# A change to a kernel

A Trainium2 kernel in raw Bass. Each change is traced through the code before it is run; then its result is given, and at the end why.

## The inputs

From the reference program:

~~~python
D_MODEL = 1024
BATCH = 1
SEQ = 512
DEPTH = 2
DEC_BATCH = 8
DEC_SEQ = 4
PAST_LEN = 2048
PAGE_SIZE = 128
N_MIXERS = 2
N_NSA = (DEPTH + 1) // 2
N_GDN = DEPTH // 2
MEM_LEN = 256
HEAD_DIM = 64
NSA_HEADS = 12
NSA_KV_HEADS = 2
NSA_GROUP = NSA_HEADS // NSA_KV_HEADS
NSA_WIDTH = NSA_HEADS * HEAD_DIM
NSA_KV_COLS = NSA_KV_HEADS * HEAD_DIM
CMP_STRIDE = 16
CMP_BLOCK = 2 * CMP_STRIDE
CMP_HIDDEN = 128
SLC_BLOCK = 64
SLC_TOPN = 16
WINDOW = 512
SLC_QBLOCK = 64
WIN_QBLOCK = 128
GDN_HEADS = 6
GDN_DK = 128
GDN_DV = 128
GDN_WIDTH = GDN_HEADS * GDN_DV
GDN_CONV = 4
GDN_CONV_CH = 2 * GDN_HEADS * GDN_DK + GDN_HEADS * GDN_DV
GDN_CHUNK = 64
XA_HEADS = 4
XA_DIM = 64
XA_WIDTH = XA_HEADS * XA_DIM
MIX_WIDTH = NSA_WIDTH + XA_WIDTH
NSA_MIX_IN = NSA_WIDTH + 6 * NSA_KV_COLS + 3 * NSA_HEADS
NSA_IN = NSA_MIX_IN + XA_WIDTH
GDN_MIX_IN = GDN_CONV_CH + GDN_WIDTH + 2 * GDN_HEADS
GDN_IN = GDN_MIX_IN + XA_WIDTH
D_FF = 4 * D_MODEL
NORM_EPS = 1e-6
L2_EPS = 1e-6
NEG_INF = -1e30
~~~

The reference program's inputs, by name, type and shape:

~~~text
x_prompt: float32 [1, 512, 1024]
x_sample: float32 [8, 4, 1024]
mem_prompt: float32 [1, 256, 1024]
cache_nsa_kv: float32 [160, 128, 1, 4, 2, 64]
cache_nsa_win: float32 [8, 1, 512, 2, 2, 64]
state_gdn_s: float32 [8, 1, 6, 128, 128]
state_gdn_conv: float32 [8, 1, 3, 2304]
cache_mem_kv: float32 [8, 2, 256, 2, 4, 64]
page_table: int32 [8, 16]
norm_mix_g: float32 [2, 1024]
norm_mem_g: float32 [2, 1024]
w_mem_kv: float32 [2, 1024, 512]
nsa_w_in: float32 [1, 1024, 1828]
cmp_pe_k: float32 [1, 32, 64]
cmp_w1_k: float32 [1, 32, 64, 128]
cmp_w2_k: float32 [1, 128, 64]
cmp_pe_v: float32 [1, 32, 64]
cmp_w1_v: float32 [1, 32, 64, 128]
cmp_w2_v: float32 [1, 128, 64]
gdn_w_in: float32 [1, 1024, 3340]
gdn_conv_w: float32 [1, 4, 2304]
gdn_a_log: float32 [1, 6]
gdn_dt_bias: float32 [1, 6]
gdn_norm_g: float32 [1, 128]
w_out: float32 [2, 1024, 1024]
norm_ffn_g: float32 [2, 1024]
w_up: float32 [2, 1024, 4096]
w_down: float32 [2, 4096, 1024]
final_norm_g: float32 [1024]
~~~

## The kernel

This version passes the check below. Parts that the changes do not touch are left out, as marked.

~~~python
from contextlib import ExitStack
import numpy as np
import concourse.bass as bass
from concourse import mybir
F32 = mybir.dt.float32
I32 = mybir.dt.int32
ALU = mybir.AluOpType
ACT = mybir.ActivationFunctionType
AX = mybir.AxisListType
P = 128
D = 1024
KT = D // P
TP, NS, DT = 512, 8, 4
# ... lines 14 to 17 left out
NKV, NG, HD = 2, 6, 64
# ... lines 19 to 39 left out
        self.at, self.size = {}, 0
# ... lines 41 to 47 left out
PROMPT_T = Table(("dist", TP), ("cdist", 4, NCP), ("cvis", 4), ("slope", 12), ("q_scale", NG))
# ... lines 49 to 80 left out
def build(nc, x_in, mem_in, w_in, common_in, prompt_in, sample_in, gdn_in, pages_in, win_in, mcache_in, conv_in,
          state_in, table_in, y_out, kv_out, win_out, conv_out_p, conv_out_s, state_out_p, state_out_s, mem_out):
    with ExitStack() as ctx:
        sem = lambda name: ctx.enter_context(nc.semaphore(name))
# ... lines 85 to 87 left out
        psum = ctx.enter_context(nc.psum_tensor("psum", [P, 8, 512], F32))
        bank = lambda b: psum[:, b, :]
        both = lambda j: psum[:, 2 * j:2 * j + 2, 0:HALF]
# ... lines 91 to 93 left out
        _, C = top.table(COMMON)
# ... lines 95 to 106 left out
        mixT = hT
# ... lines 108 to 141 left out
        CX = NKV * TP // 16 + 2
# ... lines 143 to 147 left out
        s_sb = [a.take(4, TP) for _ in range(2)] + [None]
# ... lines 149 to 151 left out
        prompt_ap, PT = a.table(PROMPT_T)
        s_sb[2] = a.take(4, TP)
        scp = [a.take(2, 32) for _ in range(3)]
        ptp = [a.take(4, P) for _ in range(3)]
        ptc = a.take(2, P, rows=NCP)
        stp = a.take(3, 24)
# ... lines 158 to 282 left out
        pt_done, pt_ready, po_done, prompt_done = map(sem, ("pt_done", "pt_ready", "po_done", "prompt_done"))
# ... lines 284 to 362 left out
        def _(sp):
# ... lines 364 to 392 left out
            def sequence(s):
# ... lines 394 to 397 left out
                if s == 1:
                    sp.wait_ge(prompt_done, 24)
# ... lines 400 to 490 left out
        PAIR = ((0, 3), (1, 3), (0, 2), (1, 2), (0, 1), (1, 1), (0, 0), (1, 0))
        unit = lambda n: (2 * (n // 8) + PAIR[n % 8][0], PAIR[n % 8][1])
        groups = lambda n: sum(unit(m)[1] + 2 for m in range(n))
# ... lines 494 to 526 left out
            last.then_inc(first_read, 1)
        def compressed_first(pe):
            pe.wait_ge(hid_ready, 1)
            for kv in range(NKV):
                pe.matmul(bank(7)[64 * kv:64 * kv + 64, 0:NCB], C["w2"][:, 0, :], chid[:, 0, 0:NCB, kv],
                          start=True, stop=True)
            for kv in range(NKV):
                last = pe.matmul(bank(7)[0:NCB, P + 64 * kv:P + 64 * kv + 64], chid[:, 1, 0:NCB, kv], C["w2"][:, 1, :],
                                 start=True, stop=True)
            last.then_inc(kvc_done, 1)
        def chunks_of_prompt(dve):
            tiles_out(dve, "nsa_in", CV)
            for kind in range(2):
                for kv in range(NKV):
                    src_ = proj[64 * kv:64 * kv + 64, CK + kind, 0:TP].rearrange("p (c l two) -> p two l c", two=2, l=8)
                    for two in range(2):
                        dve.tensor_copy(xtp[64 * two:64 * two + 64, kind, :, 32 * kv:32 * kv + 32], src_[:, two, :, :])
                last = dve.tensor_copy(xtp[:, kind, :, 64:66],
                                       C["pe"][:, kind, :].rearrange("p (half l) -> p l half", half=2))
            last.then_inc(xtp_ready, 1)
        def block_sums_of_prompt(dve, own):
            dve.wait_ge(pab_ready, 1)
            own(dve.tensor_tensor(pebias, pab[:, :, 0, 64], pab[:, :, 1, 65], ALU.add))
            for kind in range(2):
                part = pab[:, kind, :, 0:64].rearrange("p h (k c) -> p h k c", k=2)
                dve.tensor_tensor(phid[:, kind, :, 0:NCP], part[:, 0, :, 0:NCP], part[:, 1, :, 1:NCP + 1], ALU.add)\
                    .then_inc(psum_ready, 1)
        def pe_nsa_prompt(pe):
            mm = pe.matmul
            pe.wait_ge(mix_mem, 5)
            pe.wait_ge(act_out, 1)
            tiles_out(pe, "nsa_in", 2 * NSA_U - 1)
            compress_prompt(pe)
            for j in range(4):
                pe.transpose(bank(0)[:, 48 * j:48 * j + 36], proj[0:36, GT, P * j:P * (j + 1)], ident[0:36, 0:36])
            pe.transpose(bank(0)[0:TS, 192:228], proj[0:36, GT, TP:TT_], ident[0:36, 0:36])
            for br, tile in enumerate((SV, WV)):
                for j in range(4):
                    last = pe.transpose(bank(1 + br)[:, P * j:P * (j + 1)], proj[:, tile, P * j:P * (j + 1)], ident)
            last.then_inc(pe_step, 1)
            compress_first(pe, 0)
            pe.wait_ge(phid_ready, 2)
            for kv in range(NKV):
                mm(bank(6)[64 * kv:64 * kv + 64, 0:NCP], C["w2"][:, 0, :], phid[:, 0, kv, 0:NCP], start=True, stop=True)
            for kv in range(NKV):
                last = mm(bank(5)[0:NCP, 64 * kv:64 * kv + 64], phid[:, 1, kv, 0:NCP], C["w2"][:, 1, :],
                          start=True, stop=True)
            last.then_inc(pe_step, 1)
            compress_first(pe, 1)
            pe.wait_ge(pkv_ready, 1)
            pe.wait_ge(kcp_zeroed, 1)
            pe.wait_ge(vg_ready, 1)
            def scores(n):
                g, qt = unit(n)
                pe.wait_ge(qs_ready, g + 1)
                nk = P * (qt + 1)
                for br, tile in enumerate((SK, WK)):
                    for kv in range(NKV):
                        r = slice(64 * kv, 64 * kv + 64)
                        if n:
                            pe.wait_ge(ps_read, 5 * (n - 1) + 2 * br + kv + 1)
                        last = mm(bank(2 * br + kv)[:, 0:nk], qs[g % 3][r, P * qt:P * (qt + 1)], proj[r, tile, 0:nk],
                                  start=True, stop=True)
                        last.then_inc(ps_done, 1)
                if n:
                    pe.wait_ge(ps_read, 5 * n)
                mm(bank(4)[:, 0:2 * NCP], qs[g % 3][:, P * qt:P * (qt + 1)], kcp, start=True, stop=True)\
                    .then_inc(ps_done, 1)
            def values(n):
                g, qt = unit(n)
                pe.wait_ge(pp_ready, n + 1)
                def turn(q):
                    pt = bank(5 + (groups(n) + q) % 2)
                    if groups(n) + q > 1:
                        pe.wait_ge(pt_ready, groups(n) + q - 1)
                    if q <= qt:
                        for r in range(4):
                            last = pe.transpose(pt[:, P * r:P * (r + 1)], s_sb[n % 3][:, r, P * q:P * (q + 1)], ident)
                    else:
                        for kv in range(NKV):
# ... lines 607 to 621 stand in the diff
                                mm(o[kv], vn[:, br, q, 64 * kv:64 * kv + 64], ptp[(groups(n) + q) % 3][:, 2 * br + kv, :],
                                   start=q == br == 0, stop=False)
                    else:
                        for kv in range(NKV):
                            last = mm(o[kv], vcp[:, 64 * kv:64 * kv + 64], ptc[:, kv, :], start=False, stop=True)
                last.then_inc(po_done, 1)
            scores(0)
            compressed_first(pe)
            scores(1)
            scores(2)
            for n in range(24):
                values(n)
        def act_nsa_prompt(act, own):
            f = act.activation
            act.wait_ge(pe_step, VG_DONE)
            f(gnat, view(bank(0)[:, 0:192], 4, 48)[:, :, 0:36], ACT.Sigmoid)
            f(gsamp, bank(0)[0:TS, 192:228], ACT.Sigmoid)
            for br in range(2):
                last = f(vn[:, br, :, :].rearrange("p j c -> p (j c)"), bank(1 + br), ACT.Copy)
            last.then_inc(vg_ready, 1)
            for kind in range(2):
                act.wait_ge(psum_ready, kind + 1)
                f(phid[:, kind, :, 0:NCP], phid[:, kind, :, 0:NCP], ACT.Silu, bias=pebias[:, kind:kind + 1])\
                    .then_inc(phid_ready, 1)
            first_halves(act, 0)
            act.wait_ge(pe_step, PKV_DONE)
            act.wait_ge(kcp_zeroed, 1)
            for kv in range(NKV):
                r = slice(64 * kv, 64 * kv + 64)
                f(kcp[r, kv, :], bank(6)[r, 0:NCP], ACT.Copy)
            f(vcp, bank(5)[0:NCP, 0:P], ACT.Copy).then_inc(pkv_ready, 1)
            def queries(g):
                if g >= 3:
                    act.wait_ge(ps_done, 5 * scored(g - 3))
                if g == 0:
                    act.wait_ge(in_prompt_t, 16)
                f(qs[g % 3], proj[:, Q0 + g, 0:TP], ACT.Copy, scale=PT["q_scale"][:, g:g + 1]).then_inc(qs_ready, 1)
            def exps(n, rows):
                nk, st = P * (unit(n)[1] + 1), stp[:, n % 3, :]
                for r in rows:
                    act.wait_ge(ps_read, 5 * n + r + 1)
                    f(s_sb[n % 3][:, r, 0:nk], s_sb[n % 3][:, r, 0:nk], ACT.Exp, bias=st[:, r:r + 1], scale=-1.0,
                      accum_out=st[:, 8 + r:9 + r])
                for kv in range(NKV if 3 in rows else 0):
                    act.wait_ge(ps_read, 5 * n + 5)
                    last = f(scp[n % 3][:, kv, 0:NCP], scp[n % 3][:, kv, 0:NCP], ACT.Exp, bias=st[:, 4 + kv:5 + kv], scale=-1.0,
                             accum_out=st[:, 12 + kv:13 + kv])
                if 3 in rows:
                    last.then_inc(pexp_ready, 1)
            def turned(n, q):
                pt = bank(5 + (groups(n) + q) % 2)
                act.wait_ge(pt_done, groups(n) + q + 1)
                if q <= unit(n)[1]:
                    f(ptp[(groups(n) + q) % 3].rearrange("p r q -> p (r q)"), pt, ACT.Copy).then_inc(pt_ready, 1)
                else:
                    f(ptc.rearrange("p r q -> p (r q)"), pt[0:NCP, 0:2 * P], ACT.Copy).then_inc(pt_ready, 1)
            queries(0)
            first_halves(act, 1)
            hidden_units(act, 0)
            act.wait_ge(hid_ready, 1)
            for g in (1, 2):
                queries(g)
            exps(0, range(4))
            compressed_out(act, 0, bank(7))
            exps(1, range(4))
            for n in range(24):
                qt = unit(n)[1]
                for q in range(qt + 2):
                    turned(n, q)
                    if q == 1 and n in (4, 6, 12):
                        queries({4: 3, 6: 4, 12: 5}[n])
                if n < 22:
                    exps(n + 2, range(4))
        def dve_nsa_prompt(dve, own):
            tt, ts, stt = dve.tensor_tensor, dve.tensor_scalar, dve.scalar_tensor_tensor
            dve.wait_ge(in_prompt_t, 16)
            dve.wait_ge(vg_ready, 1)
            def biased(n):
                g, qt = unit(n)
                nk, st, s, sc = P * (qt + 1), stp[:, n % 3, :], s_sb[n % 3], scp[n % 3]
                if n >= 3:
                    dve.wait_ge(pt_done, groups(n - 2))
                slope = lambda kv: PT["slope"][:, 6 * kv + g:6 * kv + g + 1]
                for r in range(4):
                    dve.wait_ge(ps_done, 5 * n + r + 1)
                    dve.tensor_tensor_reduce(s[:, r, 0:nk], bank(r)[:, 0:nk], PT["dist"][:, TP - nk:TP], slope(r % 2),
                                             -NEG, ALU.add, ALU.min, st[:, r:r + 1]).then_inc(ps_read, 1)
                dve.wait_ge(ps_done, 5 * n + 5)
                for kv in range(NKV):
                    last = dve.tensor_tensor_reduce(sc[:, kv, 0:NCP], bank(4)[:, NCP * kv:NCP * (kv + 1)],
                                                    PT["cdist"][:, qt, :], slope(kv), -NEG, ALU.add, ALU.min,
                                                    st[:, 4 + kv:5 + kv])
                last.then_inc(ps_read, 1)
            def scaled(n):
                g, qt = unit(n)
                nk, st, s, sc = P * (qt + 1), stp[:, n % 3, :], s_sb[n % 3], scp[n % 3]
                dve.wait_ge(pexp_ready, n + 1)
                own(dve.reciprocal(st[:, 16:22], st[:, 8:14]))
                own(tt(st[:, 16:22], st[:, 16:22], gnat[:, qt, 6 * g:6 * g + 6], ALU.mult))
                own(ts(st[:, 20:22], st[:, 20:22], PT["cvis"][:, qt:qt + 1], None, ALU.mult))
                tt(s[:, :, 0:nk], s[:, :, 0:nk], bcast(st[:, 16:20], P, 4, nk), ALU.mult)
                tt(sc[:, :, 0:NCP], sc[:, :, 0:NCP], bcast(st[:, 20:22], P, 2, NCP), ALU.mult)\
                    .then_inc(pp_ready, 1)
# ... lines 725 to 731 stand in the diff
            biased(2)
# ... lines 733 to 741 stand in the diff
            def compress(s, kind, products):
                if (kind, products[0]) == (0, "both"):
                    pe.wait_ge(in_cmp[s % 2], 16 * NPAGE * (s // 2 + 1))
                    pe.wait_ge(wab_ready, 1)
                    pe.wait_ge(kvc_ready, s)
                if (kind, products[0]) == (1, "both"):
                    pe.wait_ge(vnew_ready, s)
                    if s > 1:
                        pe.wait_ge(seq_done, s - 1)
                for product in products:
                    if product == "even":
                        pe.wait_ge(diff_ready, 2 * (s - 1) + kind + 1)
                    to = bank(6 + kind)[:, P * ORDER[product]:P * (ORDER[product] + 1)]
                    for lp in range(8):
                        at = 8 * kind + lp
                        w = dict(both=wab[kind][:, lp, :], even=w1[kind][:, lp, :], odd=w1[kind][:, 8 + lp, :])[product]
                        x = dict(both=page_cmp[s % 2][:, :, 16 * at + 8:16 * at + 16],
                                 even=page_cmp[s % 2][:, :, 16 * at:16 * at + 8], odd=step[:, :, at, :])[product]
                        last = mm(to, w, x, start=lp == 0, stop=lp == 7)
                if products[-1] == "odd":
                    last.then_inc((key_done, w1_used)[kind], 1)
            def compressed(s):
                pe.wait_ge(hid_ready, s + 1)
                for kv in range(NKV):
                    mm(bank(6)[64 * kv:64 * kv + 64, 0:NCB], C["w2"][:, 0, :], chid[:, 0, 0:NCB, kv],
                       start=True, stop=True)
                for kv in range(NKV):
                    last = mm(bank(6)[0:NCB, P + 64 * kv:P + 64 * kv + 64], chid[:, 1, 0:NCB, kv], C["w2"][:, 1, :],
                              start=True, stop=True)
                last.then_inc(kvc_done, 1)
            def turn_output(s):
                pe.wait_ge(osb_ready, s + 1)
                to = bank(7)[:, 320:320 + ROWS]
                mm(to, osb[:, 0, :], ST["pair"], start=True, stop=False)
                mm(to, osb[:, 1, :], ST["pair"], start=False, stop=False)
                return mm(to, osb[ROWS:P, 2, :], ST["pair"][ROWS:P, :], start=False, stop=True)
            def new_rows(s):
                pe.wait_ge(qb_ready, s + 1)
                pe.wait_ge(hsum_ready, 2 * (s + 1))
                for br in range(2):
                    pe.transpose(bank(7)[0:DT, P * br:P * (br + 1)], vst[:, br, :], ident)
                if s:
                    turn_output(s - 1)
                mm(bank(7)[0:ROWS, 256:292], ST["pick"][0:TS, s, :], gsamp, start=True, stop=True)
                mm(bank(7)[ROWS:P, 256:292], ST["pick"][0:TS, s, :], gsamp, start=True, stop=True)\
                    .then_inc(vnew_done, 1)
            def scores(s):
                pe.wait_ge(kvc_ready, s + 1)
                pe.wait_ge(in_pages[s % 2], 16 * (NPAGE + 1) * (s // 2 + 1))
                if s:
                    pe.wait_ge(spt_ready, 4 * s)
                pg, kn = page_kv[s % 2], slice(TP + DT * s, TP + DT * (s + 1))
                q = qb[:, 0:ROWS]
                mm(bank(5)[0:ROWS, 16:16 + NCB], q, kc[:, s % 2, 0:NCB], start=True, stop=True)
                for half in range(2):
                    mm(bank(4)[ROWS * half:ROWS * (half + 1), 0:WIN // 2], q,
                       wcache[s % 2][:, WIN // 2 * half:WIN // 2 * (half + 1)], start=True, stop=True)
                mm(bank(5)[:, 0:2 * DT], qb, proj[:, SK:WK + 1:WK - SK, kn], start=True, stop=True).then_inc(sc_done, 1)
                for b in range(2):
                    for half in range(2):
                        j = 8 * half + 4 * b
                        last = mm(bank(b)[ROWS * half:ROWS * (half + 1), :], q, pg[:, j:j + 4, 0:P], start=True, stop=True)
                last.then_inc(sc_done, 1)
            def importance(s):
                pe.wait_ge(cp_ready, s + 1)
                same = ST["same"][0:ROWS, :]
                mm(bank(2)[:, 0:129], same, low[:, S_CMP - 1:S_CMP + P], start=True, stop=True)
                mm(bank(2)[:, 129:193], same, low[:, S_CMP:S_CMP + 64], start=True, stop=True)\
                    .then_inc(imp_done, 1)
            i64 = ident[0:ROWS, 0:ROWS]
            def turn_window(s):
                pe.wait_ge(wexp_ready, s + 1)
                for j in range(2):
                    pe.transpose(bank(4)[:, 256 + P * j:256 + P * (j + 1)], ssc[:, S_WIN + P * j:S_WIN + P * (j + 1)], ident)
                pe.transpose(bank(4)[0:DT, P:P + ROWS], low[:, S_WNEW:S_WNEW + DT], i64).then_inc(spt_done, 1)
            o_slc, o_win = [[bank(3)[ROWS * i:ROWS * (i + 1), P * b:P * (b + 1)] for i in range(2)] for b in range(2)]
            o_cmp = bank(3)[ROWS:P, 2 * P:3 * P]
            def window_values(s):
                pe.wait_ge(spt_ready, 4 * s + 1)
                pe.wait_ge(osb_ready, s)
# ... lines 822 to 847 left out
            pe.wait_ge(prompt_done, 24)
# ... lines 849 to 889 left out
        def act_nsa_sample(act, own):
            f = act.activation
            def output(s):
                act.wait_ge(so_done, s + 1)
                act.wait_ge(os_ready, s + 1)
                if s:
                    act.wait_ge(vnew_done, s + 1)
                for b in range(2):
                    f(osb[:, b, :], bank(3)[:, P * b:P * (b + 1)], ACT.Copy, scale=osc[:, b:b + 1])
                f(osb[ROWS:P, 2, :], bank(3)[ROWS:P, 2 * P:3 * P], ACT.Copy, scale=gr[ROWS:P, 2:3]).then_inc(osb_ready, 1)
# ... lines 900 to 902 left out
            for s in range(NS):
# ... lines 904 to 934 left out
                output(s)
                if s < NS - 1:
                    compressed_out(act, s + 1, bank(6))
        def dve_nsa_sample(dve, own, before_last):
# ... lines 939 to 943 left out
            def queries(s):
# ... lines 945 to 947 left out
                for kv in range(NKV):
# ... lines 949 to 971 left out
            def output(s):
                for kv in range(NKV):
                    r = slice(64 * kv, 64 * kv + 64)
                    last = dve.tensor_copy(mixT[r, 0:NG, TP + DT * s:TP + DT * (s + 1)],
                                           bank(7)[r, 320 + 32 * kv:344 + 32 * kv].rearrange("p (g t) -> p g t", g=NG))
                last.then_inc(seq_done, 1)
# ... lines 978 to 989 left out
            for s in range(NS):
# ... lines 991 to 1007 left out
                if s:
                    output(s - 1)
# ... lines 1010 to 1040 left out
            output(NS - 1)
# ... lines 1042 to 1314 left out
        def act_gdn(act, own):
            f = act.activation
            n = [Inverse(), Inverse()]
            def output_squares(ci):
# ... lines 1319 to 1321 left out
                f(view(osq[:, 0:GH * R], GH, R), mixT[:, 0:GH, cols], ACT.Square).then_inc(cn_sq, 1)
            act.wait_ge(bexp_ready, 1)
            for ci, (R, cols, squares, merges) in enumerate(CHUNKS):
# ... lines 1325 to 1353 left out
                if R == P:
# ... lines 1355 to 1357 left out
                    for x in range(2):
                        act.wait_ge(oc_done, 2 * ci + x + 1)
                        out(x, mixT[:, :, cols], BB, P).then_inc(oc_ready, 1)
# ... lines 1361 to 1374 left out
                f(mixT[:, 0:GH, cols], view(bank(5)[:, 0:GH * TS], GH, TS), ACT.Copy).then_inc(oc_ready, 1)
# ... lines 1376 to 1415 left out
        def dve_gdn(dve, own, before_last, after_last):
# ... lines 1417 to 1419 left out
            for ci, (R, cols, squares, merges) in enumerate(CHUNKS):
# ... lines 1421 to 1516 left out
                for h in range(GH):
# ... lines 1518 to 1522 left out
                    x = mixT[:, h, 0:TP]
# ... lines 1524 to 1526 left out
                    if h == GH - 1:
                        x = mixT[:, 0:GH, TP:TT_]
# ... lines 1529 to 1542 left out
        def _(pe):
# ... lines 1544 to 1629 left out
            def out(name, ts, pr, xq, after=lambda g, place: None):
                mixed = lambda t: mixT[:, t, :] if t < 6 else pr[:, xq + t - 6, :]
# ... lines 1632 to 1673 left out
            def memory_attention(l):
# ... lines 1675 to 1677 left out
                def scores(qt):
                    if qt == 0:
# ... lines 1680 to 1685 left out
                    else:
                        pe.wait_ge(xpt_ready, 5 * l + qt)
                    for hp in range(2):
                        for hh in range(2):
                            last = mm(bank(4 + hh)[:, MEM * hp:MEM * (hp + 1)],
                                      pr[64 * hh:64 * hh + 64, xq + hp, P * qt:P * (qt + 1)],
# ... lines 1692 to 1992 left out
        def _(dve):
# ... lines 1994 to 2075 left out
            mixed_pairs = mixT.rearrange("p (k two) t -> p k two t", two=2)[:, 0:3]
# ... lines 2077 to 2181 left out
            def memory_attention(l):
# ... lines 2183 to 2194 left out
                unit = lambda n: ((4 if n < 4 else 1), b["stat"][:, n % 2, :])
                def maxima(n):
                    heads, st = unit(n)
                    dve.wait_ge(xm_ready, 5 * l + n + 1)
                    own(dve.tensor_reduce(st[:, 0:heads], banks(4, 2).rearrange("p (r c) -> p r c", r=4)
                                          if n < 4 else bank(4)[:, 0:MEM], AX.X, ALU.max))
                    ts(st[:, 0:heads], st[:, 0:heads], -HD ** -0.5, None, ALU.mult).then_inc(xmax_ready, 1)
                def scaled(n):
                    heads, st = unit(n)
                    dve.wait_ge(xs_ready, 5 * l + n + 1)
                    own(dve.reciprocal(st[:, 8:8 + heads], st[:, 4:4 + heads]))
                    sm = b["sm"][n % 2][:, 0:heads, :]
                    tt(sm, sm, bcast(st[:, 8:8 + heads], P, heads, MEM), ALU.mult).then_inc(xp_ready, 1)
                def output(n):
                    dve.wait_ge(xo_done, 5 * l + n + 1)
                    if n < 4:
                        dve.tensor_copy(pr[:, xq:xq + 2, P * n:P * (n + 1)], view(bank(6)[:, 0:2 * P], 2, P))\
                           .then_inc(mix_mem, 1)
                    else:
                        for hh in range(2):
                            r = slice(64 * hh, 64 * hh + 64)
                            o = bank(6)[r, 0:P].rearrange("p (h s c) -> p h s c", h=2, s=NS)
                            last = dve.tensor_copy(
                                pr[r, xq:xq + 2, TP:TT_].rearrange("p h (s t) -> p h s t", s=NS),
                                o[:, :, :, 4 * hh:4 * hh + DT])
                        last.then_inc(mix_mem, 1)
                return queries, maxima, scaled, output
            def gdn_in():
                for t in (ban, gcn, egt, kr2):
                    dve.memset(t, 0.0)
                queries, maxima, scaled, output = memory_attention(1)
# ... lines 2226 to 2242 left out
                def late(g):
                    if 2 <= g <= 5:
                        output(g - 2)
                    if 1 <= g <= 5:
                        scaled(g - 1)
                    if g == 12:
                        lengths_dve(dve, own)
                def after(g):
# ... lines 2251 to 2259 left out
                    if g == 6:
                        output(4)
# ... lines 2262 to 2269 left out
            def nsa_in():
                queries, maxima, scaled, output = memory_attention(0)
# ... lines 2272 to 2274 left out
                def late(g):
                    if 2 <= g <= 5:
                        output(g - 2)
                    if 1 <= g <= 5:
                        scaled(g - 1)
                def after(g):
# ... lines 2281 to 2283 left out
                    if g == 6:
                        output(4)
# ... lines 2286 to 2304 left out
            def before_out0():
                dve.wait_ge(prompt_done, 24)
# ... lines 2307 to 2331 left out
def constants():
# ... lines 2333 to 2346 left out
    c["slope"] = np.tile(slopes, (P, 1))
    c["q_scale"] = (f(-HD ** -0.5) / slopes).reshape(NKV, NG).repeat(HD, 0)
    row = ar(ROWS)
    kv, g, t = row // 32, row % 32 // 4, row % 4
# ... lines 2351 to 2389 left out
def kernel(**inputs):
# ... lines 2391 to 2412 left out
    heads = lambda x: x.reshape(-1, NKV, NG, HD).transpose(0, 2, 1, 3).reshape(x.shape[0], -1)
    gates = w[:, 1536:1572].reshape(D, NKV, NG, 3)[..., [1, 2, 0]].transpose(0, 2, 3, 1).reshape(D, 36)
# ... lines 2415 to 2423 left out
    kv = a["cache_nsa_kv"][:, :, 0]
    ck = kv[:, :, 0:2].reshape(NPHYS, 4, 2, 8, 2, 2, NKV, HD).transpose(0, 4, 7, 5, 3, 2, 1, 6).reshape(NPHYS, P, 256)
# ... lines 2426 to 2452 left out
    kvr = o["kv"].transpose(2, 1, 0).reshape(TT_, 6, NKV, HD)
    wk = o["win_o"][:, :, 0:512].transpose(0, 2, 1)
    wv = o["win_o"][:, :, 512:].reshape(NS, P, 4, P).transpose(0, 2, 1, 3).reshape(NS, WIN, P)
    old = np.stack([wk, wv], 2).reshape(NS, WIN, 2, NKV, HD)
    new = kvr[TP:, 4:6].reshape(NS, DT, 2, NKV, HD)
# ... lines 2458 to 2460 left out
    res = (y[:TP][None], y[TP:].reshape(NS, DT, D), kvr[:TP, 0:4][None, :, None], kvr[TP:, 0:4].reshape(NS, DT, 1, 4, NKV, HD),
# ... lines 2462 to 2467 left out
~~~

## The check

Each version is built for the chip and then run in the instruction-level simulator with its race detector on. The run must end, and the outputs must be finite and agree with the reference within bounds. A version can fail by a data race, a semaphore race, a deadlock, NaN or inf, wrong values, a read of memory that it has not written, or a refusal by the build. The simulator fills memory that was never written with NaN and refuses most reads of bytes that still belong to an earlier tile.

## Change 1, to the kernel above

~~~diff
--- before.py
+++ after.py
@@ -607,15 +607,16 @@
                             last = pe.transpose(pt[0:NCP, P * kv:P * (kv + 1)], scp[n % 3][:, kv, 0:NCP], ident)
                     last.then_inc(pt_done, 1)
                 turn(0)
-                if n:
-                    pe.wait_ge(prompt_done, n)
+                if n > 1:
+                    pe.wait_ge(prompt_done, n - 1)
+                at = P * (n % 2)
                 for q in range(qt + 2):
                     if q <= qt:
                         turn(q + 1)
                     if q == qt and n < 21:
                         scores(n + 3)
                     pe.wait_ge(pt_ready, groups(n) + q + 1)
-                    o = [bank(7)[64 * kv:64 * kv + 64, 0:P] for kv in range(NKV)]
+                    o = [bank(7)[64 * kv:64 * kv + 64, at:at + P] for kv in range(NKV)]
                     if q <= qt:
                         for br in range(2):
                             for kv in range(NKV):
@@ -725,7 +726,8 @@
             def output(n):
                 dve.wait_ge(po_done, n + 1)
                 g, qt = unit(n)
-                dve.tensor_copy(mixT[:, g, P * qt:P * (qt + 1)], bank(7)[:, 0:P]).then_inc(prompt_done, 1)
+                dve.tensor_copy(mixT[:, g, P * qt:P * (qt + 1)], bank(7)[:, P * (n % 2):P * (n % 2) + P])\
+                    .then_inc(prompt_done, 1)
             biased(0)
             biased(1)
             scaled(0)
@@ -733,9 +735,9 @@
             for n in range(24):
                 if n < 23:
                     scaled(n + 1)
-                output(n)
                 if n < 21:
                     biased(n + 3)
+                output(n)
         def pe_nsa_sample(pe):
             mm = pe.matmul
             w1 = [view(ring[kind], 16, P) for kind in range(2)]
~~~

### Trace

1. Hunks in order.
 - PE `values(n)`: the wait goes from `prompt_done >= n` (n>0) to `prompt_done >= n - 1` (n>1). A new `at = P * (n % 2)` moves the outputs `o` in bank 7 from columns 0:128 to `at:at + P`.
 - DVE `output(n)`: the copy into `mixT` reads bank 7 columns 0:128 or 128:256 by parity.
 - DVE loop: `output(n)` moves behind `biased(n + 3)`.

2. Shapes and operands. Even n uses fp32 columns 0:128, odd n 128:256, so both halves lie in the one 2 KiB bank 7 of 512 columns. Both `o[kv]` span partitions 0:128 between them, which is all four quadrants. PE writing PSUM and DVE copying from PSUM are legal, and writer and reader compute the same parity.

3. Does the moved `output` make a cycle? At iteration n DVE runs `scaled(n+1)`, `biased(n+3)`, `output(n)`.
 - `biased(n+3)` needs `ps_done` up to 5(n+3)+5, from `scores(n+3)`, issued in `values(n)` at q == qt. It also needs `pt_done >= groups(n+1)`, the last turn of unit n, issued just before those scores.
 - `values(n)` reaches that point with `pp_ready >= n+1` (`scaled(n)`, DVE iteration n-1) and `prompt_done >= n-1` (`output(n-2)`, iteration n-2).
 - `scores(n+3)` needs `ps_read` up to 5(n+3), from `biased(n+2)`, iteration n-1.
 - n=0: `scores(3)` needs `ps_read` 15, from the preamble's `biased(2)`. n=20: `scores(23)` needs 115, from `biased(22)` in iteration 19.
 - On ACT, `exps(n+1)` comes before `turned(n, ·)` and needs `biased(n+1)`, already past.
 No cycle, so no deadlock from these lines.

4. Does unit n overwrite the half still being read from n-2? For n=2 the wait is `prompt_done >= 1`, so `output(0)` has completed; for n=23 it is 22, so `output(21)` has. Same-column reuse is therefore ordered.

5. Does `start` damage the neighbouring half? `start=q==br==0` is true only at q=0, br=0. By the Trainium skill's PSUM page a first matmul clears the written bits over the whole bank in its quadrants, but leaves the data. Unit n-1's matmuls precede it in PE program order, and no later one of them accumulates. Sums stay right.

6. Is the earlier tenant of bank 7 gone? `compressed_first` uses columns from 0 and from 128; ACT's `compressed_out(act, 0, bank(7))` reads them. ACT issues that ahead of `turned(0, 0)`, whose `pt_ready` increment the first value matmul waits for. ACT is FIFO, so the new odd half, first written in unit 1, is later still. That access holds. The body of `compressed_out` is left out.

7. Can PE write one half while DVE reads the other? Take n=1, qt=3. The `prompt_done` wait is skipped. Before the first matmul into columns 128:256 PE waits for:
 - `pp_ready >= 2`, from `scaled(1)`, which is DVE iteration 0 before `biased(3)` and before `output(0)`;
 - `pt_ready` 4 and 5 for the turns, then 6, all from ACT. ACT needs `exps(2)` first, hence `ps_read` 15, from `biased(2)`.
 None of these follows `output(0)`, which sits behind all of `biased(3)` and reads columns 0:128 after `po_done >= 1`. Even `scores(4)`, at q=3, only requires `ps_read` through 20, the end of `biased(3)`, still ahead of `output(0)`.

8. The same at a middle trip. For n=10, `prompt_done >= 9` proves `output(8)`; `output(9)` is unordered with unit 10's matmuls. At n=23, 22 proves `output(21)`, leaving `output(22)` open. The old `prompt_done >= n` was the line that ordered this pair. DVE's `biased(n+2)`, four reductions over up to 512 columns plus two small ones, now lies before the read and makes it later.

9. Does disjoint columns make that harmless? The PSUM page says a TensorE write and a VectorE read in one bank and quadrant collide even at disjoint columns, and that guarding must be by bank × quadrant. Here all four quadrants are shared, so this is a PSUM bank conflict with no ordering semaphore.

10. The rest. After the loop, `prompt_done` still reaches 24 only after `output(23)`, so the waits for 24 in `sp`, `pe_nsa_sample` and `before_out0` still cover the `mixT` writes. `biased(n+3)` does not touch bank 7 or `mixT`, so the swap moves no other data.

11. Weighing. Values, slots and progress hold. The one fault is the unordered PE write against DVE read in bank 7, from unit 1 on. Some schedules may keep the two apart, since PE first waits for a transpose and an ACT copy, but no semaphore does. The forecast is a reported PSUM bank conflict; the remaining doubt is whether the detector judges by bank or by bytes.

Verdict before the run: it fails with a data race (chance of passing: 24 in 100).

### Result

The version failed with a data race.

~~~text
PsumBankConflict: PSUM bank conflict (core 0): PE WRITE(psum) and the earlier DVE READ(psum) both use PSUM bank 7, partitions 0-31, and nothing orders them: the earlier instruction is DVE instruction #196 and engine PE is only synchronized with DVE instructions through #183.
Prior Instruction I-12335 : DVE TensorCopy wait:S[po_done]>=1 out=[dt.float32@sbuf_set+5318:[[53060, 128], [1, 128]]] in=[dt.float32@psum_set+3584:[[4096, 128], [1, 128]]]  update:S[prompt_done]++1
Current Instruction I-2826 :  PE Matmult wait:S[pt_ready]>=6 out=[dt.float32@psum_set+3712:[[4096, 64], [1, 128]]] in=[dt.float32@sbuf_set+48158:[[53060, 128], [1, 128]], dt.float32@sbuf_set+16454:[[53060, 128], [1, 64]]] start_tensor_calc=True stop_tensor_calc=False tile_size=(128, 64) tile_position=(0, 0) 
~~~

## Why change 1 failed

Another version passed the same check. Against the failing version (the hunks that bear on the fault; 2 others are left out):

~~~diff
--- before.py
+++ after.py
@@ -607,16 +607,15 @@
                             last = pe.transpose(pt[0:NCP, P * kv:P * (kv + 1)], scp[n % 3][:, kv, 0:NCP], ident)
                     last.then_inc(pt_done, 1)
                 turn(0)
-                if n > 1:
-                    pe.wait_ge(prompt_done, n - 1)
-                at = P * (n % 2)
+                if n:
+                    pe.wait_ge(prompt_done, n)
                 for q in range(qt + 2):
                     if q <= qt:
                         turn(q + 1)
                     if q == qt and n < 21:
                         scores(n + 3)
                     pe.wait_ge(pt_ready, groups(n) + q + 1)
-                    o = [bank(7)[64 * kv:64 * kv + 64, at:at + P] for kv in range(NKV)]
+                    o = [bank(7)[64 * kv:64 * kv + 64, 0:P] for kv in range(NKV)]
                     if q <= qt:
                         for br in range(2):
                             for kv in range(NKV):
@@ -726,18 +729,20 @@
             def output(n):
                 dve.wait_ge(po_done, n + 1)
                 g, qt = unit(n)
-                dve.tensor_copy(mixT[:, g, P * qt:P * (qt + 1)], bank(7)[:, P * (n % 2):P * (n % 2) + P])\
-                    .then_inc(prompt_done, 1)
-            biased(0)
-            biased(1)
-            scaled(0)
-            biased(2)
+                dve.tensor_copy(mixT[:, g, P * qt:P * (qt + 1)], bank(7)[:, 0:P]).then_inc(prompt_done, 1)
+            for n in range(3):
+                biased(n)
+                biased_compressed(n)
+                if n == 1:
+                    scaled(0)
             for n in range(24):
                 if n < 23:
                     scaled(n + 1)
                 if n < 21:
                     biased(n + 3)
                 output(n)
+                if n < 21:
+                    biased_compressed(n + 3)
         def pe_nsa_sample(pe):
             mm = pe.matmul
             w1 = [view(ring[kind], 16, P) for kind in range(2)]
~~~

Bank 7 lost its PE/DVE ordering. The failing version puts odd units at `at = P * (n % 2)` and relaxes `pe.wait_ge(prompt_done, n)` to `n - 1`, skipped for n = 1. Both halves are columns 0:128 and 128:256 of the same bank.

The message names the first pair. DVE's TensorCopy with `po_done>=1` is `output(0)`, reading from psum+3584. The Matmult writes from psum+3712, 128 elements further, and waits `pt_ready>=6`: groups(1) = 5, plus q = 0, plus 1. So it is unit 1's first value matmul. Its `pp_ready >= 2` covers `scaled(1)`, but `output(0)` follows that and `biased(3)` in DVE order. Nothing PE waited for comes after the copy; the message says PE is synchronized only through #183, while the copy is #196.

The deciding rule, in the message and the PSUM page, is guarding by bank and quadrant, not by column. In the first hunk shown the restored `if n:` / `pe.wait_ge(prompt_done, n)` cures it; the two hunks shown return writer and reader to columns 0:128. The second keeps `biased(n + 3)` ahead of `output(n)`, with a `biased_compressed(n + 3)`, whose body is not printed, behind it; so a `biased` call ahead of the copy was not in itself the fault.

A chip would be harmed when the accesses overlap in time: the PSUM page reports `PSUM_COLLISION`, status 1004 and wrong read data, even at disjoint columns. Not run on a chip.

The trace in hindsight. The forecast was right, by the real cause: steps 7 to 9 decided it, and step 7's unit 1 with `pt_ready` 6 is exactly the reported pair.

Step 8 is false in one place. Shortly after taking n=23 it says "DVE's `biased(n+2)` ... now lies before the read". The loop runs `biased` only under `if n < 21`, so units 22 and 23, whose preceding `output` is in iterations 21 and 22, have no such reductions before it. The missing order there stands anyway.

Step 6 rested partly on the left-out body of `compressed_out`. The result settles step 11's doubt: the detector judges by bank and partitions. Step 3's absence of a deadlock beyond this point was not run in the failing version.

To carry over. When a PSUM accumulator is double-buffered and its reuse wait is relaxed by one trip, check that the two buffers lie in different banks or quadrants. Disjoint columns of one bank still need the engine-to-engine wait.
